# Finer hand-over of the first two activation slices to the tensor engine, and a later weight-split step before the feed-forward of layer 0

A Trainium2 kernel in raw Bass, reviewed for correctness before it was run.

## The reference

~~~python
import jax, jax.numpy as jnp
from jax import lax
import numpy as np
D_MODEL = 1024
BATCH = 1
SEQ = 256
DEPTH = 2
CHUNK = 64
Q_BLOCK = 128
EPS = 1e-6
N_MOD = 6
MLA_HEADS = 8
MLA_NOPE = 64
MLA_ROPE = 32
MLA_V = 64
Q_LORA = 256
KV_LORA = 128
ROPE_BASE = 10000.0
SB_HEADS = 8
SB_HEAD_DIM = 64
MLA_WIDTH = MLA_HEADS * MLA_V
SB_WIDTH = SB_HEADS * SB_HEAD_DIM
MIX_WIDTH = MLA_WIDTH + SB_WIDTH
IN_COLS = Q_LORA + KV_LORA + MLA_ROPE + 3 * SB_WIDTH
SPLIT_POINTS = (Q_LORA, Q_LORA + KV_LORA, Q_LORA + KV_LORA + MLA_ROPE,
                Q_LORA + KV_LORA + MLA_ROPE + SB_WIDTH,
                Q_LORA + KV_LORA + MLA_ROPE + 2 * SB_WIDTH)
D_FF = 2560
N_EXPERTS = 8
TOP_K = 2
D_FF_EXPERT = 3584
N_DENSE = (DEPTH + 1) // 2
N_MOE = DEPTH // 2
kernel_name = 'hymba_mla_stickbreaking_moe_adaln_chunk_causal'
def rms_norm(x, g):
    xf = x.astype(jnp.float32)
    y = xf * lax.rsqrt(jnp.mean(xf * xf, axis=-1, keepdims=True) + EPS)
    return (y * g.astype(jnp.float32)).astype(x.dtype)
def apply_rotary(x, cos, sin):
    half = x.shape[-1] // 2
    x1, x2 = x[..., :half], x[..., half:]
    cos = cos.astype(x.dtype)
    sin = sin.astype(x.dtype)
    return jnp.concatenate([x1 * cos - x2 * sin, x2 * cos + x1 * sin], axis=-1)
def swiglu(x, w_gate, w_up, w_down):
    return (jax.nn.silu(x @ w_gate) * (x @ w_up)) @ w_down
def sweep_query_blocks(q, block_fn):
    b, h, s, dq = q.shape
    nb = s // Q_BLOCK
    qb = jnp.moveaxis(q.reshape(b, h, nb, Q_BLOCK, dq), 2, 0)
    out = lax.map(lambda args: block_fn(args[0], args[1]), (qb, jnp.arange(nb)))
    return jnp.moveaxis(out, 0, 2).reshape(b, h, s, out.shape[-1])
def mla_attention(q, k, v):
    scale = (MLA_NOPE + MLA_ROPE) ** -0.5
    key_chunk = jnp.arange(k.shape[2]) // CHUNK
    def block(qblk, i):
        q_chunk = (i * Q_BLOCK + jnp.arange(Q_BLOCK)) // CHUNK
        allowed = key_chunk[None, :] <= q_chunk[:, None]
        logits = jnp.einsum('bhqd,bhkd->bhqk', qblk, k,
                            preferred_element_type=jnp.float32) * scale
        logits = jnp.where(allowed, logits, -jnp.inf)
        p = jax.nn.softmax(logits, axis=-1)
        return jnp.einsum('bhqk,bhkd->bhqd', p.astype(v.dtype), v)
    return sweep_query_blocks(q, block)
def stick_breaking_attention(q, k, v):
    scale = SB_HEAD_DIM ** -0.5
    key_idx = jnp.arange(k.shape[2])
    def block(qblk, i):
        q_idx = i * Q_BLOCK + jnp.arange(Q_BLOCK)
        strict = key_idx[None, :] < q_idx[:, None]
        z = jnp.einsum('bhqd,bhkd->bhqk', qblk, k,
                       preferred_element_type=jnp.float32) * scale
        log_keep = jnp.where(strict, jax.nn.log_sigmoid(-z), 0.0)
        key_axis = log_keep.ndim - 1
        log_stick = lax.cumsum(log_keep, axis=key_axis, reverse=True) - log_keep
        a = jnp.where(strict, jnp.exp(jax.nn.log_sigmoid(z) + log_stick), 0.0)
        return jnp.einsum('bhqk,bhkd->bhqd', a.astype(v.dtype), v)
    return sweep_query_blocks(q, block)
def token_mixer(h, cos, sin, w_in, g_q_lat, w_uq, g_kv_lat, w_ukv, g_grp_mla, g_grp_sb, w_out):
    b, s, _ = h.shape
    proj = h @ w_in
    c_q, c_kv, k_rope, q_sb, k_sb, v_sb = jnp.split(proj, SPLIT_POINTS, axis=-1)
    q = (rms_norm(c_q, g_q_lat) @ w_uq).reshape(b, s, MLA_HEADS, MLA_NOPE + MLA_ROPE)
    q_nope = q[..., :MLA_NOPE]
    q_rope = apply_rotary(q[..., MLA_NOPE:], cos[:, :, None, :], sin[:, :, None, :])
    kv = (rms_norm(c_kv, g_kv_lat) @ w_ukv).reshape(b, s, MLA_HEADS, MLA_NOPE + MLA_V)
    k_nope, v_mla = kv[..., :MLA_NOPE], kv[..., MLA_NOPE:]
    k_rope = apply_rotary(k_rope, cos, sin)
    q_mla = jnp.concatenate([q_nope, q_rope], axis=-1)
    k_mla = jnp.concatenate(
        [k_nope, jnp.broadcast_to(k_rope[:, :, None, :], (b, s, MLA_HEADS, MLA_ROPE))], axis=-1)
    o_mla = mla_attention(q_mla.transpose(0, 2, 1, 3), k_mla.transpose(0, 2, 1, 3),
                          v_mla.transpose(0, 2, 1, 3))
    o_mla = o_mla.transpose(0, 2, 1, 3).reshape(b, s, MLA_WIDTH)
    def heads(t):
        return t.reshape(b, s, SB_HEADS, SB_HEAD_DIM).transpose(0, 2, 1, 3)
    o_sb = stick_breaking_attention(heads(q_sb), heads(k_sb), heads(v_sb))
    o_sb = o_sb.transpose(0, 2, 1, 3).reshape(b, s, SB_WIDTH)
    merged = jnp.concatenate([rms_norm(o_mla, g_grp_mla), rms_norm(o_sb, g_grp_sb)], axis=-1)
    return merged @ w_out
def moe_swiglu(h, w_router, b_router, w_gate, w_up, w_down):
    b, s, d = h.shape
    t = h.reshape(b * s, d)
    logits = (t @ w_router + b_router).astype(jnp.float32)
    top_vals, top_idx = lax.top_k(logits, TOP_K)
    top_w = jax.nn.softmax(top_vals, axis=-1)
    combine = jnp.sum(jax.nn.one_hot(top_idx, N_EXPERTS, dtype=jnp.float32) * top_w[..., None],
                      axis=1).astype(t.dtype)
    out = jnp.zeros_like(t)
    for e in range(N_EXPERTS):
        out = out + combine[:, e:e + 1] * swiglu(t, w_gate[e], w_up[e], w_down[e])
    return out.reshape(b, s, d)
def setup_inputs(seed: int = 0) -> dict:
    key = jax.random.key(seed)
    ks = jax.random.split(key, 24)
    f32 = jnp.float32
    def nrm(k, shape, scale):
        return jax.random.normal(k, shape, f32) * scale
    def gain(k, shape):
        return 1.0 + 0.1 * jax.random.normal(k, shape, f32)
    offset = jax.random.randint(ks[2], (BATCH, 1), 0, 64) * CHUNK
    positions = (offset + jnp.arange(SEQ, dtype=jnp.int32)[None, :]).astype(jnp.int32)
    return {
        'x': nrm(ks[0], (BATCH, SEQ, D_MODEL), 1.0),
        'c': nrm(ks[1], (BATCH, D_MODEL), 1.0),
        'positions': positions,
        'w_ada': nrm(ks[3], (DEPTH, D_MODEL, N_MOD * D_MODEL), 0.5 * D_MODEL ** -0.5),
        'b_ada': nrm(ks[4], (DEPTH, N_MOD * D_MODEL), 0.02),
        'g_mix': gain(ks[5], (DEPTH, D_MODEL)),
        'g_ffn': gain(ks[6], (DEPTH, D_MODEL)),
        'w_in': nrm(ks[7], (DEPTH, D_MODEL, IN_COLS), D_MODEL ** -0.5),
        'g_q_lat': gain(ks[8], (DEPTH, Q_LORA)),
        'w_uq': nrm(ks[9], (DEPTH, Q_LORA, MLA_HEADS * (MLA_NOPE + MLA_ROPE)), Q_LORA ** -0.5),
        'g_kv_lat': gain(ks[10], (DEPTH, KV_LORA)),
        'w_ukv': nrm(ks[11], (DEPTH, KV_LORA, MLA_HEADS * (MLA_NOPE + MLA_V)), KV_LORA ** -0.5),
        'g_grp_mla': gain(ks[12], (DEPTH, MLA_WIDTH)),
        'g_grp_sb': gain(ks[13], (DEPTH, SB_WIDTH)),
        'w_out': nrm(ks[14], (DEPTH, MIX_WIDTH, D_MODEL), MIX_WIDTH ** -0.5),
        'w_ff_gate': nrm(ks[15], (N_DENSE, D_MODEL, D_FF), D_MODEL ** -0.5),
        'w_ff_up': nrm(ks[16], (N_DENSE, D_MODEL, D_FF), D_MODEL ** -0.5),
        'w_ff_down': nrm(ks[17], (N_DENSE, D_FF, D_MODEL), D_FF ** -0.5),
        'w_router': nrm(ks[18], (N_MOE, D_MODEL, N_EXPERTS), D_MODEL ** -0.5),
        'b_router': nrm(ks[19], (N_MOE, N_EXPERTS), 0.01),
        'w_ex_gate': nrm(ks[20], (N_MOE, N_EXPERTS, D_MODEL, D_FF_EXPERT), D_MODEL ** -0.5),
        'w_ex_up': nrm(ks[21], (N_MOE, N_EXPERTS, D_MODEL, D_FF_EXPERT), D_MODEL ** -0.5),
        'w_ex_down': nrm(ks[22], (N_MOE, N_EXPERTS, D_FF_EXPERT, D_MODEL), D_FF_EXPERT ** -0.5),
        'g_final': gain(ks[23], (D_MODEL,)),
    }
def reference(x, c, positions, w_ada, b_ada, g_mix, g_ffn, w_in, g_q_lat, w_uq, g_kv_lat,
              w_ukv, g_grp_mla, g_grp_sb, w_out, w_ff_gate, w_ff_up, w_ff_down, w_router,
              b_router, w_ex_gate, w_ex_up, w_ex_down, g_final):
    half = MLA_ROPE // 2
    inv_freq = ROPE_BASE ** (-jnp.arange(half, dtype=jnp.float32) / half)
    ang = positions.astype(jnp.float32)[..., None] * inv_freq
    cos, sin = jnp.cos(ang), jnp.sin(ang)
    c_act = jax.nn.silu(c)
    for layer in range(DEPTH):
        mod = c_act @ w_ada[layer] + b_ada[layer]
        shift_m, scale_m, gate_m, shift_f, scale_f, gate_f = [
            m[:, None, :] for m in jnp.split(mod, N_MOD, axis=-1)]
        h = rms_norm(x, g_mix[layer]) * (1.0 + scale_m) + shift_m
        mixed = token_mixer(h, cos, sin, w_in[layer], g_q_lat[layer], w_uq[layer],
                            g_kv_lat[layer], w_ukv[layer], g_grp_mla[layer], g_grp_sb[layer],
                            w_out[layer])
        x = x + gate_m * mixed
        h = rms_norm(x, g_ffn[layer]) * (1.0 + scale_f) + shift_f
        if layer % 2 == 0:
            i = layer // 2
            y = swiglu(h, w_ff_gate[i], w_ff_up[i], w_ff_down[i])
        else:
            i = layer // 2
            y = moe_swiglu(h, w_router[i], b_router[i], w_ex_gate[i], w_ex_up[i], w_ex_down[i])
        x = x + gate_f * y
    return rms_norm(x, g_final)
_drawn_inputs = setup_inputs
def setup_inputs(seed=0):
    import zlib
    import numpy as np
    out = dict(_drawn_inputs(seed))
    spreads = {}
    factors = {'g_q_lat': 3.918, 'b_router': 7.861}
    for name, (base, spread) in spreads.items():
        noise = np.random.default_rng([zlib.crc32(name.encode()), seed]).standard_normal(out[name].shape)
        drawn = base * np.exp(spread * noise) if base else spread * noise
        out[name] = __import__('jax').numpy.asarray(drawn.astype(out[name].dtype))
    for name, factor in factors.items():
        out[name] = (out[name] * factor).astype(out[name].dtype)
    return out
~~~

## The kernel before

This version passed the check below.

Parts that the change does not touch are left out, as marked.

~~~python
import math
from contextlib import ExitStack
from itertools import islice
import numpy as np
import concourse.bass as bass
from concourse import mybir
ALU = mybir.AluOpType
ACT = mybir.ActivationFunctionType
AX = mybir.AxisListType
F32 = mybir.dt.float32
F32R = mybir.dt.float32r
I32 = mybir.dt.int32
U32 = mybir.dt.uint32
P = 128
EPS = 1e-6
CHUNK = 64
MASKED = -1e30
ROPE_BASE = 10000.0
EXP_LN = "natural_log_exp_and_others"
ABSENT = 4096.0
RAW = 7
HALF = 64
SPLIT = 3
PAIR_SPLIT = 5
UNIT = 2048
TURN = (6.28125, float(np.float32(0.0019350051879882812)), float(2 * np.pi - 6.28125 - 0.0019350051879882812))
ROUND = 12582912.0
PI_IN = 3.1415925
def trunk_kernel(nc, x_in, c_in, positions, w_ada, b_ada, g_mix, g_ffn, w_in, g_q_lat, w_uq, g_kv_lat,
                 w_ukv, g_grp_mla, g_grp_sb, w_out, w_ff_gate, w_ff_up, w_ff_down, w_router, b_router,
                 w_ex_gate, w_ex_up, w_ex_down, g_final, out):
    L, D, _ = w_ada.shape
    T = x_in.shape[1]
    G = T // P
    KD = D // P
    QL, KVL = g_q_lat.shape[1], g_kv_lat.shape[1]
    MW, SW = g_grp_mla.shape[1], g_grp_sb.shape[1]
    HD = 64
    H = SW // HD
    QW = w_uq.shape[2] // H
    RO = QW - HD
    RH = RO // 2
    LAT = QL + KVL + RO
    FF = w_ff_gate.shape[2]
    E, FE = w_ex_gate.shape[1], w_ex_gate.shape[3]
    FC, EC = FF // 512, FE // 512
# ... lines 47 to 49 left out
    POOL_SUMS = [(0, 6), (0, 7), (0, 8), (1, 10), (1, 11)]
# ... lines 51 to 80 left out
    IN_FF = range(10, 20)
    ada_units = [(l, c, half) for l, c in chunks for half in range(2)]
    FF_FIRST = 3
# ... lines 84 to 154 left out
    for n, s in enumerate(stream):
        split_at[n] = counts[s[3]]
        counts[s[3]] += 1
    sums_of_dve = [r for r, c in enumerate(chunks) if c not in POOL_SUMS]
    units_of = {use: [n for n, s in enumerate(stream) if s[3] == use] for use in counts}
    S0 = counts["split"]
    NU = len(order)
# ... lines 162 to 165 left out
    PAIRS = E // 2
    COLS = 6
# ... lines 168 to 174 left out
    PU = len(pair_order)
    pair_at = {u: j for j, u in enumerate(pair_order)}
    LAST = EC - 1
    SEL_L, SEL_S = 1, 2
# ... lines 179 to 183 left out
    with ExitStack() as ctx:
        def sb(name, shape, dt=F32, where=None):
            return (where or ctx).enter_context(nc.sbuf_tensor(name, shape, dt))
        def sem(name):
            return ctx.enter_context(nc.semaphore(name))
        bank = [ctx.enter_context(nc.psum_tensor(f"bank{i}", [P, 512], F32)) for i in range(8)]
# ... lines 190 to 214 left out
        late.close()
        h_hi = sb("h_hi", [P, KD, T], F32R)
        h_lo = sb("h_lo", [P, KD, T], F32R)
        ident = sb("ident", [P, P])
        ones = sb("ones", [P, P])
# ... lines 220 to 329 left out
        sq_done = sem("sq_done"); var_done = sem("var_done"); rstd_done = sem("rstd_done"); y_done = sem("y_done")
        h_tp = sem("h_tp"); hf_done = sem("hf_done"); h_done = sem("h_done")
        lat_done = sem("lat_done"); vsb_done = sem("vsb_done"); qk_done = sem("qk_done")
        z_ready = sem("z_ready"); zm_done = sem("zm_done"); ln_done = sem("ln_done"); keep_done = sem("keep_done")
# ... lines 334 to 364 left out
        ONE_LAYER = 3
# ... lines 366 to 374 left out
        def _(sp):
            def wait_freed(old):
                use, count = stream[old][3], split_at[old] + 1
                if use == "split":
                    sp.wait_ge(lo_done, count)
                elif use == "pe":
                    sp.wait_ge(plain_used, count)
                elif use == "dve":
                    sp.wait_ge(vec_used, count)
                else:
# ... lines 385 to 417 left out
            def load_expert_unit(n, kind, c, half, e):
                slot = n % RAW
                if kind == "down":
                    r0 = c * 512 + half * 256
                    src = w_ex_down[0, bass.ds(e, 1), r0:r0 + 256, :].rearrange("o (p k) n -> p (o k) n", p=P)
                    dst = raw[:, slot, :].rearrange("p (k n) -> p k n", k=2)
                else:
                    w = w_ex_gate if kind == "gate" else w_ex_up
                    src = w[0, bass.ds(e, 1), half * 512:(half + 1) * 512, c * 512:(c + 1) * 512].rearrange(
                        "o (k p) n -> p (o k) n", p=P)
                    dst = raw[:, slot, :].rearrange("p (k n) -> p k n", k=4)
                sp.dma_start(dst, src).then_inc(unit_in[slot], 16)
            def load_pair(done, of_l, of_s, first=False):
                at_s = []
                for j, (who, kind, c, half) in enumerate(pair_order):
                    if who == "S" and not at_s:
                        at_s.append(of_s())
                    if first and j < RAW:
# ... lines 436 to 462 left out
        def _(pool):
            n = 0
            for t in (ident, from_here, before, chunked, strict, ones, slot_no):
                if t is slot_no:
                    pool.iota(t[:, :], pattern=[[1, P]], base=0, channel_multiplier=0,
                              allow_small_or_imprecise_dtypes=True).then_inc(pool_own, 1)
# ... lines 469 to 498 left out
            for i in range(2):
                for j, part in enumerate(TURN):
                    src = ang[:, :, :] if j == 0 else rest[:, i, :, :]
                    then(pool.tensor_scalar(trig[:, 0, :, :], turns[:, i, :, :], -part, None, ALU.mult))
                    then(pool.tensor_tensor(rest[:, i, :, :], trig[:, 0, :, :], src, ALU.add))
            then(pool.tensor_scalar(rest[:, 1, :, :], rest[:, 1, :, :], float(np.pi / 2), None, ALU.add))
            pool.tensor_scalar(rest[:, :, :, :], rest[:, :, :, :], PI_IN, -PI_IN, ALU.min, ALU.max).then_inc(angles, 1)
# ... lines 506 to 532 left out
        def _(act_e):
            own = [0]
            def link(ins):
                ins.then_inc(act_own, 1)
                own[0] += 1
                act_e.wait_ge(act_own, own[0])
            def hi(s):
                n = units_of["split"][s]
                words = stream[n][1] * stream[n][2]
# ... lines 542 to 549 left out
            def evacuate(m, dst, gain, shift, ks=KD):
                for k in range(ks):
                    if k % 2 == 0:
                        act_e.wait_ge(h_tp, 4 * m + k // 2 + 1)
                    src = bank[k // 2][:, (k % 2) * T:(k % 2 + 1) * T]
                    if shift is None:
                        act_e.activation(dst[:, k, :], src, ACT.Copy, scale=gain(k)).then_inc(hf_done, 1)
                    else:
                        act_e.activation(dst[:, k, :], src, ACT.Identity, bias=shift(k), scale=gain(k)).then_inc(hf_done, 1)
            def hi_of(n, dst, raw_at, used_at):
                act_e.wait_ge(unit_in[(N0 + n) % RAW], raw_at)
# ... lines 561 to 568 left out
            for l in range(L):
# ... lines 570 to 575 left out
                else:
                    hi(s); s += 1
                    hi(s); s += 1
                for g in range(G):
                    if l > 0:
# ... lines 581 to 583 left out
                if l == 0:
                    hi(s); s += 1
                    act_e.wait_ge(h_tp, 4)
                    for j in range(2, 4):
# ... lines 588 to 590 left out
                    for k in range(4):
                        act_e.activation(hf[:, k, :], bank[k // 2][:, (k % 2) * T:(k % 2 + 1) * T], ACT.Identity,
                                         bias=scol(0)(k), scale=gcol(0)(k)).then_inc(hf_done, 1)
                    hi(s); s += 1
                    act_e.wait_ge(angles, 1)
                    act_e.activation(trig[:, :, :, :], rest[:, :, :, :], ACT.Sin).then_inc(trig_done, 1)
                    act_e.preload_act_table_set(EXP_LN)
                    for _ in range(3):
                        hi(s); s += 1
                    act_e.wait_ge(late_rows, 2)
                    act_e.wait_ge(mod_done, 2)
                    for k in range(4, KD):
                        act_e.activation(hf[:, k, :], hf[:, k, :], ACT.Identity,
                                         bias=scol(0)(k), scale=gcol(0)(k)).then_inc(hf_done, 1)
                    for _ in range(2):
                        hi(s); s += 1
                    act_e.wait_ge(trig2, 4)
                else:
                    act_e.wait_ge(mod_done, 4 * l + 2)
                    evacuate(m, hf, gcol(0), scol(0))
                    for _ in range(3):
                        hi(s); s += 1
                def out_of_psum(i):
                    act_e.wait_ge(split_used, ends["q" if i < 2 else "k", l])
# ... lines 615 to 626 left out
                if l == 1:
                    hi(s); s += 1
                rstd_of(4 * l + 1, 4)
                act_e.wait_ge(split_used, ends["v", l])
                for g in range(G):
                    act_e.activation(v_sb[:, g, :], bank[2 + g][:, :], ACT.Copy).then_inc(vsb_done, 1)
                for _ in range(1 if l == 0 else 2):
                    hi(s); s += 1
                act_e.wait_ge(lat_tp, 2 * l + 2)
                for b in range(3):
                    col = 8 + 2 * l + b if b < 2 else 12 + l
                    src = bank[0][:, b * T:(b + 1) * T] if b < 2 else bank[1][:, 0:T]
                    act_e.activation(lat_t[:, b, :], src, ACT.Copy, scale=cols2[:, col:col + 1]).then_inc(latt_done, 1)
                out_of_psum(0)
                out_of_psum(1)
                act_e.wait_ge(plain_used, ends["uq", l])
                for g in range(G):
# ... lines 644 to 646 left out
                    act_e.activation(q_tok[:, g, 5:8, :], bank[bq + 1][:, 0:3 * QW].rearrange("p (h c) -> p h c", c=QW),
                                     ACT.Copy, scale=float(QW) ** -0.5).then_inc(qtok_done, 1)
                hi(s); s += 1
                if l == 0:
                    out_of_psum(2)
# ... lines 652 to 658 left out
                if l == 1:
                    hi(s); s += 1
                    out_of_psum(2)
                    out_of_psum(3)
                for i in range(0, 8, 2):
                    act_e.wait_ge(qk_tp, 8 * l + i + 1)
                    dst = (q_t if i < 4 else k_t)[:, 2 * (i % 4):2 * (i % 4) + 2, :]
                    act_e.activation(dst, bank[(4 + i) % 8][0:QW, :].rearrange("p (h t) -> p h t", t=T),
                                     ACT.Copy).then_inc(qt_act, 1)
                hi(s); s += 1
                for i in range(6 + 2):
                    if i < 6:
# ... lines 671 to 676 left out
                        link(act_e.activation(kb, kb, ACT.Exp, scale=-1.0))
                        act_e.activation(kb, kb, ACT.Ln, bias=1.0).then_inc(ln_done, 1)
                        act_e.wait_ge(max_done, t + 1)
                        heads = 4 if i < 2 else 2
                        w = 512 // heads
                        c0 = 4 * i if i < 2 else H + 2 * (i - 2)
                        for h in range(heads):
                            pr = probs[:, i % 2, h * w:(h + 1) * w]
                            act_e.activation(pr, pr, ACT.Exp, bias=neg_max[:, c0 + h:c0 + h + 1],
                                             accum_out=sums[:, c0 + h:c0 + h + 1]).then_inc(p_done, 1)
                    if i >= 2:
                        j = i - 2
                        t = 6 * l + j
                        act_e.wait_ge(w_done, t + 1)
                        if j >= 2:
                            act_e.wait_ge(pv_done, t - 1)
                        act_e.activation(sticks[:, j % 2, :], zm[:, j % 3, :], ACT.Exp).then_inc(stick_done, 1)
                    if (l, i) == (0, 6):
                        hi(s); s += 1
                act_e.wait_ge(stick_done, 6 * (l + 1))
                for i in range(2):
                    for k in range(4 * i, 4 * i + 4):
                        if k % 2 == 0:
                            act_e.wait_ge(h_tp, 4 * (m + 1) + k // 2 + 1)
                        gain = 14 + 4 * l + k if k < 4 else 22 + 4 * l + k - 4
                        act_e.activation(hf[:, k, :], bank[k // 2][:, (k % 2) * T:(k % 2 + 1) * T], ACT.Copy,
                                         scale=cols2[:, gain:gain + 1]).then_inc(hf_done, 1)
                    for g in range(G):
                        junk = (q_sbt if g == 0 else k_sbt)[:, 2 * i:2 * i + 2, :]
                        act_e.activation(junk, y[:, g, i * 512:(i + 1) * 512].rearrange("p (a b) -> p a b", a=2),
                                         ACT.Square, accum_out=squares[:, 2 * g + i:2 * g + i + 1]).then_inc(sq_done, 1)
                rstd_of(4 * l + 2, 4)
                hi(s); s += 1
                def first_parts(c):
                    act_e.wait_ge(split_used, ends["out", l, c] - 1)
                    act_e.wait_ge(rstd_done, 4 * l + 3)
                    for g in range(G):
                        act_e.activation((probs if c == 0 else probs_t)[:, g, :], bank[4 * (1 - c) + g][:, :], ACT.Copy,
                                         scale=rstd[:, 2 * g:2 * g + 1]).then_inc(first_part, 1)
                first_parts(0)
                if l == 0:
                    hi(s); s += 1
                first_parts(1)
                if l == 0:
                    for _ in range(2):
                        hi(s); s += 1
                for g in range(G):
                    act_e.wait_ge(x_done, 8 * l + 3 + g)
                    act_e.activation(y[:, g, :], x[:, g, :], ACT.Square, accum_out=squares[:, g:g + 1]).then_inc(sq_done, 1)
                rstd_of(4 * l + 3, G)
                if l == 1:
                    pair_hi_of(0, 0)
                act_e.wait_ge(mod_done, 4 * l + 4)
                evacuate(m + 2, hfn if l == 0 else hfm, gcol(1), scol(1), KD if l == 0 else KD - 2)
                if l == 0:
                    for j, (kind, c, half) in enumerate(ff_order):
                        if j >= FF_FIRST:
                            hi(s); s += 1
                        if (kind, half) == ("up", 1):
                            act_e.wait_ge(split_used, ends["gate", c])
                            if c > 0:
                                act_e.wait_ge(a_done, 2 * c)
                            for i in range(2):
                                act_e.activation(act[:, 2 * i:2 * i + 2, :], bank[i][:, :].rearrange("p (k t) -> p k t", t=T),
                                                 ACT.Silu).then_inc(silu_done, 1)
            def modulated_rows(of):
                for i in of:
                    g, half = i // 2, i % 2
                    act_e.wait_ge(ym_tp, i + 1)
                    act_e.activation(y[:, g, half * 512:(half + 1) * 512], bank[i][:, :], ACT.Copy).then_inc(ym_done, 1)
            pair_hi_of(0, 1)
            modulated_rows(range(4))
            act_e.wait_ge(rd_done, 1)
            act_e.activation(tw[:, :, 1], tw[:, :, 0], ACT.Exp).then_inc(re_done, 1)
            def weighted_rows():
                for i in range(2):
                    act_e.activation(ye_hi[:, i * 512:(i + 1) * 512], bank[4 + i][:, :], ACT.Copy,
                                     scale=w_slot[:, 0:1]).then_inc(yel_done, 1)
                for i in range(2):
                    act_e.activation(ys_hi[:, i * 512:(i + 1) * 512], bank[6 + i][:, :], ACT.Copy,
                                     scale=w_slot[:, 1:2]).then_inc(yes_done, 1)
            def evacuate_l(n, half):
                act_e.wait_ge(hgl_ready, n * 2 + (half + 1))
                act_e.activation(hg_hi[:, 4 * half:4 * half + 4, :],
                                 bank[3 * half][:, :].rearrange("p (k t) -> p k t", t=P), ACT.Copy).then_inc(hgl_high, 1)
            def evacuate_s(n):
                act_e.wait_ge(hgs_ready, n + 1)
                act_e.activation(gs_pack[:, :, 0:HALF], bank[3][:, :].rearrange("p (k t) -> p k t", t=HALF),
                                 ACT.Copy).then_inc(hgs_high, 1)
            def keep_selection(i, n, ready, dst, done):
                act_e.wait_ge(ready, n + 1)
                act_e.activation(dst[:, :], bank[0][:, 0:T], ACT.Copy).then_inc(done, 1)
                act_e.activation(w_slot[:, i:i + 1], bank[0][:, T:T + 1], ACT.Copy).then_inc(done, 1)
            def pair(p):
                def used(u):
# ... lines 772 to 858 left out
                    if (kind, half) == ("up", 1):
                        if c > 0:
                            high_t(c - 1)
                        used(("gate", c, 1))
                        act_e.activation(in_blocks(e_act[:, :]), by_row_pairs(bank[0][:, :]), ACT.Silu).then_inc(x_silu, 1)
                    if u == ("down", LAST, 0):
                        high_t(LAST)
            act_e.wait_ge(place_done, 1)
            more = act_e.value_load(full_i[0:1, 0:1])
            with act_e.If(more > P):
                with act_e.Fori(0, E) as q:
                    rest_of_expert(q)
                act_e.wait_ge(split_used, S0 + 2 * E * NU)
                rest_rows()
                act_e.wait_ge(x_added, 1)
            act_e.preload_act_table_set(EXP_LN)
            for g in range(G):
                act_e.wait_ge(fin_x, 2 * g + 2)
                act_e.activation(y[:, g, :], x[:, g, :], ACT.Square, accum_out=squares[:, g:g + 1]).then_inc(sq_done, 1)
            rstd_of(4 * L, G)
        @block.vector
        def _(dve):
            own = [0]
            def link(ins):
                ins.then_inc(dve_own, 1)
                own[0] += 1
                dve.wait_ge(dve_own, own[0])
            def lo(s):
                n = units_of["split"][s]
                words = stream[n][1] * stream[n][2]
                dve.wait_ge(hi_done, s + 1)
                dve.tensor_tensor(w_lo[:, s % SPLIT, 0:words], raw[:, n % RAW, 0:words],
                                  w_hi[:, s % SPLIT, 0:words].bitcast(F32), ALU.subtract).then_inc(lo_done, 1)
            nsq = [0]
            def variance(cols):
                nsq[0] += cols[-1][1]
                dve.wait_ge(sq_done, nsq[0])
                for i, (a, b, w) in enumerate(cols):
                    ins = dve.tensor_scalar(squares[:, a:b], squares[:, a:b], 1.0 / w, EPS, ALU.mult, ALU.add)
                    if i + 1 < len(cols):
                        link(ins)
                ins.then_inc(var_done, 1)
            def split_operand(m, src, parts=range(4)):
                for j in parts:
                    dve.wait_ge(hf_done, 8 * m + 2 * j + 2)
                    part = slice(2 * j, 2 * j + 2)
                    dve.tensor_copy(h_hi[:, part, :], src[:, part, :]).then_inc(h_done, 1)
                    dve.wait_ge(h_done, 8 * m + 2 * j + 1)
                    dve.tensor_tensor(h_lo[:, part, :], src[:, part, :], h_hi[:, part, :].bitcast(F32),
                                      ALU.subtract).then_inc(h_done, 1)
            def normalise(norm):
                dve.wait_ge(rstd_done, norm + 1)
                for g in range(G):
                    dve.tensor_scalar(y[:, g, :], x[:, g, :], rstd[:, g:g + 1], None, ALU.mult).then_inc(y_done, 1)
            def first_mod(half, done):
                ks = slice(4 * half, 4 * half + 4)
                c0, c1 = 4 * half, KD + 4 * half
                at = bank[7][:, 0:16] if half == 0 else bank[0][:, LAT:LAT + 16]
                dve.tensor_tensor(mod[:, 0, 0, 0, ks], at[:, c0:c0 + 4], cols1[:, c0:c0 + 4], ALU.add).then_inc(done, 1)
                link(dve.tensor_tensor(modt[:, 0, ks], at[:, c1:c1 + 4], cols1[:, c1:c1 + 4], ALU.add))
                dve.scalar_tensor_tensor(out=mod[:, 0, 0, 1, ks], in0=modt[:, 0, ks], scalar=1.0,
                                         in1=cols1[:, 96 + 4 * half:96 + 4 * half + 4], op0=ALU.add, op1=ALU.mult).then_inc(done, 1)
            def mod_shift(l, i, b, c0):
                p0 = l * 48 + 24 * i
                dve.tensor_tensor(mod[:, l, i, 0, :], bank[b][:, c0:c0 + KD], cols1[:, p0:p0 + KD], ALU.add).then_inc(mod_done, 1)
            def mod_gain(l, i, b, c0):
                p0 = l * 48 + 24 * i + KD
                gcol = 96 + 16 * i + 8 * l
                link(dve.tensor_tensor(modt[:, i, :], bank[b][:, c0:c0 + KD], cols1[:, p0:p0 + KD], ALU.add))
                dve.scalar_tensor_tensor(out=mod[:, l, i, 1, :], in0=modt[:, i, :], scalar=1.0,
                                         in1=cols1[:, gcol:gcol + KD], op0=ALU.add, op1=ALU.mult).then_inc(mod_done, 1)
            def gate_half(b, r, gate, half, bias, biases):
                dve.wait_ge(crossed, r + 1)
                dve.wait_ge(bias_in, 16 * biases)
                c = slice(half * 512, (half + 1) * 512)
                dve.tensor_tensor(gate[:, c], bias, bank[b][:, :], ALU.add).then_inc(gate_done, 1)
            vec = [0]
            def sum_unit():
                n = units_of["dve"][vec[0]]
                r, half = sums_of_dve[vec[0] // 2], vec[0] % 2
                vec[0] += 1
                w = unit_view(n)
                unit_wait(dve, n)
                if r not in IN_FF:
                    dst = ring_sum[:, r % 2, :]
                    if r >= 2 and half == 0:
                        dve.wait_ge(crossed, r - 1)
                else:
                    dst = ff_sum[:, r - IN_FF.start, :]
                for k in range(4):
                    ck = cols2[:, 4 * half + k:4 * half + k + 1]
                    if half == 0 and k == 0:
# ... lines 951 to 980 left out
            for l in range(L):
                m = ONE_LAYER * l
                RM = 4 if l == 0 else IN_FF.stop
# ... lines 984 to 1070 left out
                for i in range(6 + 2):
# ... lines 1072 to 1078 left out
                    if i >= 2:
# ... lines 1080 to 1082 left out
                        dve.tensor_tensor(zm[:, j % 3, :], zm[:, j % 3, :], bank[1][:, :],
                                          ALU.subtract).then_inc(w_done, 1)
                    if i < 6:
                        t = 6 * l + i
# ... lines 1087 to 1158 left out
                if l == 0:
# ... lines 1160 to 1163 left out
                    def gated_ff(c):
# ... lines 1165 to 1173 left out
                        dve.tensor_tensor(a_lo[:, c % 2, :, :], act[:, :, :], a_hi[:, c % 2, :, :].bitcast(F32),
                                          ALU.subtract).then_inc(a_done, 1)
                    for j, (kind, c, half) in enumerate(ff_order):
                        if j >= FF_FIRST:
# ... lines 1178 to 1189 left out
                    add_gated(gate_f, (ends["down", FC - 1],) * 2, {0: 3, 1: 4, 2: 5},
                              lambda i: act[:, 2 * i:2 * i + 2, :].rearrange("p a t -> p (a t)"))
            def lo_of(n, hi, lo, hi_at):
                dve.wait_ge(hi_done, hi_at)
                dve.tensor_tensor(lo, raw[:, (N0 + n) % RAW, :], hi.bitcast(F32), ALU.subtract).then_inc(lo_done, 1)
            def pair_lo_of(p, j):
                i = (p * PU + j) % PAIR_SPLIT
# ... lines 1197 to 1211 left out
            for g in range(G):
                ins = dve.max_index(topi[:, g, :], top[:, g, :], logits[:, g, :])
                own[0] += 1
                ins.then_inc(dve_own, 1)
            dve.tensor_tensor(tw[:, :, 0], top[:, :, 1], top[:, :, 0], ALU.subtract).then_inc(rd_done, 1)
            dve.wait_ge(dve_own, own[0])
            link(dve.tensor_copy(topf[:, :, :], topi[:, :, :]))
# ... lines 1219 to 1298 left out
            def weighted_low_rows(n):
                for i in range(2):
                    c = slice(i * 512, (i + 1) * 512)
                    dve.wait_ge(yel_done, n * 2 + (i + 1))
                    dve.scalar_tensor_tensor(out=ye_lo[:, c], in0=bank[4 + i][:, :], scalar=w_slot[:, 0:1],
                                             in1=ye_hi[:, c].bitcast(F32), op0=ALU.mult, op1=ALU.subtract).then_inc(yll_done, 1)
                for i in range(2):
                    c = slice(i * 512, (i + 1) * 512)
                    dve.wait_ge(yes_done, n * 2 + (i + 1))
                    dve.scalar_tensor_tensor(out=ys_lo[:, c], in0=bank[6 + i][:, :], scalar=w_slot[:, 1:2],
                                             in1=ys_hi[:, c].bitcast(F32), op0=ALU.mult, op1=ALU.subtract).then_inc(yls_done, 1)
            def split_l(n, half):
                dve.wait_ge(hgl_high, n * 2 + (half + 1))
                part = slice(4 * half, 4 * half + 4)
                dve.tensor_tensor(hg_lo[:, part, :], bank[3 * half][:, :].rearrange("p (k t) -> p k t", t=P),
                                  hg_hi[:, part, :].bitcast(F32), ALU.subtract).then_inc(hgl_done, 1)
            def split_s(n):
                dve.wait_ge(hgs_high, n + 1)
                dve.tensor_tensor(gs_pack[:, :, HALF:P], bank[3][:, :].rearrange("p (k t) -> p k t", t=HALF),
                                  gs_pack[:, :, 0:HALF].bitcast(F32), ALU.subtract).then_inc(hgs_done, 1)
            def add_rows(n):
                for i in range(4):
# ... lines 1321 to 1327 left out
            def pair(p):
# ... lines 1329 to 1332 left out
                def low_l(c):
                    dve.wait_ge(ehi_done, p * EC + (c + 1))
                    dve.tensor_tensor(e_lo[:, :, :], bank[1][:, :].rearrange("p (k t) -> p k t", t=P),
                                      e_hi[:, :, :].bitcast(F32), ALU.subtract).then_inc(elo_done, 1)
                def gated_s(c):
                    dve.wait_ge(fsilu, p * EC + (c + 1))
# ... lines 1339 to 1344 left out
                    dve.wait_ge(fhi_done, p * EC + (c + 1))
                    dve.tensor_tensor(l, f_act[:, :, :], h.bitcast(F32), ALU.subtract).then_inc(flo_done, 1)
                for j, u in enumerate(pair_order):
                    who, kind, c, half = u
# ... lines 1349 to 1404 left out
            def rest_low_rows(n):
                for i in range(2):
                    c = slice(i * 512, (i + 1) * 512)
                    dve.wait_ge(x_ye, n * 2 + (i + 1))
                    dve.tensor_tensor(ye_lo[:, c], bank[4 + i][:, :], ye_hi[:, c].bitcast(F32),
                                      ALU.subtract).then_inc(x_yl, 1)
            def rest_add_rows(n):
                for i in range(4):
# ... lines 1413 to 1417 left out
            def rest_of_expert(q):
# ... lines 1419 to 1424 left out
                def low_t(c):
                    dve.wait_ge(x_ehi, q * EC + (c + 1))
                    dve.tensor_tensor(e_lo[:, :, :], bank[2][:, :].rearrange("p (k t) -> p k t", t=P),
                                      e_hi[:, :, :].bitcast(F32), ALU.subtract).then_inc(x_elo, 1)
                for j, u in enumerate(order):
                    kind, c, half = u
                    lo_of(j, w_hi[:, j % SPLIT, :], w_lo[:, j % SPLIT, :], q * NU + (S0 + E * NU + j + 1))
                    if u == ("gate", 0, 0):
                        for i in range(2):
                            dve.wait_ge(x_high, q * 2 + (i + 1))
                            part = slice(4 * i, 4 * i + 4)
                            dve.tensor_tensor(hg_lo[:, part, :], bank[6 + i][:, :].rearrange("p (k t) -> p k t", t=P),
                                              hg_hi[:, part, :].bitcast(F32), ALU.subtract).then_inc(x_hg, 1)
                    if u == ("gate", 0, 1):
                        rest_low_rows(q)
# ... lines 1440 to 1480 left out
        def _(pe):
            mm = pe.matmul
            def product(o, lh, ll, rh, rl, first, last):
                mm(o, lh, rh, start=first, stop=False, skip_group_check=True)
                mm(o, lh, rl, start=False, stop=False, skip_group_check=True)
                return mm(o, ll, rh, start=False, stop=last, skip_group_check=True)
            plain = [0]
            def plain_unit():
                n = units_of["pe"][plain[0]]
                plain[0] += 1
                unit_wait(pe, n)
                return unit_view(n)
            def across(r, b, c0=None, fresh=True):
                if r in sums_of_dve:
                    pe.wait_ge(vec_used, 2 * sums_of_dve.index(r) + 2)
                    src = ff_sum[:, r - IN_FF.start, :] if r in IN_FF else ring_sum[:, r % 2, :]
                else:
                    i = POOL_SUMS.index(chunks[r])
                    pe.wait_ge(pool_sums, 8 * i + 8)
                    src = pool_sum[:, i, :]
                if c0 is None:
                    last = mm(bank[b][:, :], ones[:, :], src, start=True, stop=True)
                else:
                    for j in range(4):
                        last = mm(bank[b][:, c0 + j:c0 + j + 1], src[:, j * P:(j + 1) * P], ones[:, 0:1], start=fresh,
                                  stop=True, skip_group_check=True)
                last.then_inc(crossed, 1)
            s = [0]
            def split_unit():
                n = units_of["split"][s[0]]
                _, k, cols, _ = stream[n]
                sl = s[0] % SPLIT
                s[0] += 1
                pe.wait_ge(lo_done, s[0])
                f = lambda w: w[:, sl, 0:k * cols].rearrange("p (k n) -> p k n", k=k)
                return f(w_hi), f(w_lo)
            def transposes(m, ready):
                pe.wait_ge(y_done, ready)
                for j in range(4):
                    for a in range(2):
                        for g in range(G):
                            k = 2 * j + a
                            last = pe.transpose(bank[j][:, a * T + g * P:a * T + (g + 1) * P], y[:, g, k * P:(k + 1) * P],
                                                ident[:, :])
                    last.then_inc(h_tp, 1)
            def operand_slices(m, kk):
                if m is not None and kk % 2 == 0:
                    pe.wait_ge(h_done, 8 * m + kk + 2)
            def rows_product(banks, cols, m=None, by_group=False):
                for half in range(2):
                    wh, wl = split_unit()
                    for g in range(G):
                        for k in range(4):
                            kk = 4 * half + k
                            if g == 0:
                                operand_slices(m, kk)
                            last = product(bank[banks + g][:, 0:cols], h_hi[:, kk, g * P:(g + 1) * P],
                                           h_lo[:, kk, g * P:(g + 1) * P], wh[:, k, :], wl[:, k, :], kk == 0, kk == 7)
                        if by_group and (half, g) == (1, 0):
                            last.then_inc(quarter_done, 1)
                    last.then_inc(split_used, 1)
            def rows_half(banks, cols, half, m=None):
                wh, wl = split_unit()
                for g in range(G):
                    for k in range(4):
                        kk = 4 * half + k
                        if g == 0:
                            operand_slices(m, kk)
                        last = product(bank[banks + g][:, 0:cols], h_hi[:, kk, g * P:(g + 1) * P],
                                       h_lo[:, kk, g * P:(g + 1) * P], wh[:, k, :], wl[:, k, :], kk == 0, kk == 7)
                last.then_inc(split_used, 1)
            def columns_half(b0, half, m=None, between=None):
                wh, wl = split_unit()
                for j in range(4):
                    if j == 3 and between is not None:
                        between()
                    for k in range(4):
                        kk = 4 * half + k
                        if j == 0:
                            operand_slices(m, kk)
                        o = bank[b0 + j // 2][:, (j % 2) * T:(j % 2 + 1) * T]
                        js = slice(j * P, (j + 1) * P)
                        last = product(o, wh[:, k, js], wl[:, k, js], h_hi[:, kk, :], h_lo[:, kk, :],
                                       kk == 0 and j % 2 == 0, kk == 7)
                last.then_inc(split_used, 1)
            def columns_product(b0, m=None):
                columns_half(b0, 0, m)
                columns_half(b0, 1, m)
            pe.wait_ge(consts, 5)
            pe.wait_ge(c_silu, 1)
            pe.wait_ge(small_in, 16 * 8)
            pe.transpose(bank[0][:, 0:P], rows1[:, :], ident[:, :])
# ... lines 1573 to 1578 left out
            for l in range(L):
                m = ONE_LAYER * l
                RM = 4 if l == 0 else IN_FF.stop
# ... lines 1582 to 1644 left out
                for i in range(8):
                    src = q_tok if i < 4 else k_tok
                    if i == 0:
                        pe.wait_ge(qkrot_done, 6 * l + 4)
# ... lines 1649 to 1655 left out
                    for a in range(2):
                        for g in range(G):
                            last = pe.transpose(bank[(4 + i) % 8][0:QW, a * T + g * P:a * T + (g + 1) * P],
                                                src[:, g, 2 * (i % 4) + a, :], ident[:, :])
                    last.then_inc(qk_tp, 1)
                pe.wait_ge(qt_act, 4 * (l + 1))
# ... lines 1662 to 1748 left out
                def group_product(b, half, operand=None, by_group=False):
                    wh, wl = split_unit()
                    for g in range(G):
                        for k in range(4):
                            kk = 4 * half + k
                            if g == 0:
                                operand_slices(operand, kk)
                            last = product(bank[b + g][:, :], h_hi[:, kk, g * P:(g + 1) * P], h_lo[:, kk, g * P:(g + 1) * P],
                                           wh[:, k, :], wl[:, k, :], k == 0, k == 3)
                        if by_group and g == 0:
# ... lines 1759 to 1809 left out
            for k in range(KD):
                if k < KD - 2:
                    pe.wait_ge(hf_done, KD * (L * ONE_LAYER - 1) + k + 1)
                else:
                    pe.wait_ge(hfm_last, k - (KD - 2) + 1)
# ... lines 1815 to 1984 left out
            def rest_scatter(n):
                pe.wait_ge(x_yl, n * 2 + 2)
                pe.wait_ge(x_sw, n + 1)
                for i in range(4):
# ... lines 1989 to 1991 left out
                    for part in (ye_hi, ye_lo):
                        last = mm(bank[6 + i % 2][:, :], sel_t[:, g * P:(g + 1) * P], part[:, half * 512:(half + 1) * 512],
                                  start=part is ye_hi, stop=part is ye_lo, skip_group_check=True)
                    last.then_inc(x_sc, 1)
            def rest_of_expert(q):
# ... lines 1997 to 2059 left out
_INS = ["x", "c", "positions", "w_ada", "b_ada", "g_mix", "g_ffn", "w_in", "g_q_lat", "w_uq", "g_kv_lat", "w_ukv",
        "g_grp_mla", "g_grp_sb", "w_out", "w_ff_gate", "w_ff_up", "w_ff_down", "w_router", "b_router", "w_ex_gate",
        "w_ex_up", "w_ex_down", "g_final"]
def kernel(**inputs):
# ... lines 2064 to 2067 left out
    for name in _INS:
        a = np.ascontiguousarray(inputs[name])
        arrays[f"in_{name}"] = a
        args.append(nc.dram_tensor(f"in_{name}", a.shape, mybir.dt.from_np(a.dtype), kind="ExternalInput").ap())
    shape = inputs["x"].shape
    out = nc.dram_tensor("out_trunk", shape, F32, kind="ExternalOutput").ap()
# ... lines 2074 to 2077 left out
~~~

## The change

The tensor engine should start each projection sooner. `split_operand` now splits slices 0 and 1 of the normalised activations one at a time, and `operand_slices` waits for each separately, so the first matmuls can begin after one evacuated slice instead of two. The `h_done` arithmetic moves from 8 to 10 increments per operand. In layer 0 the third feed-forward weight rounding on ScalarE moves behind the squares and `rstd_of`, so that it no longer delays the norm.

~~~diff
--- before.py
+++ after.py
@@ -717,15 +717,16 @@
                 if l == 0:
                     hi(s); s += 1
                 first_parts(1)
                 if l == 0:
-                    for _ in range(2):
-                        hi(s); s += 1
+                    hi(s); s += 1
                 for g in range(G):
                     act_e.wait_ge(x_done, 8 * l + 3 + g)
                     act_e.activation(y[:, g, :], x[:, g, :], ACT.Square, accum_out=squares[:, g:g + 1]).then_inc(sq_done, 1)
                 rstd_of(4 * l + 3, G)
-                if l == 1:
+                if l == 0:
+                    hi(s); s += 1
+                else:
                     pair_hi_of(0, 0)
                 act_e.wait_ge(mod_done, 4 * l + 4)
                 evacuate(m + 2, hfn if l == 0 else hfm, gcol(1), scol(1), KD if l == 0 else KD - 2)
                 if l == 0:
@@ -899,12 +900,20 @@
                         link(ins)
                 ins.then_inc(var_done, 1)
             def split_operand(m, src, parts=range(4)):
                 for j in parts:
+                    if j == 0:
+                        for k in range(2):
+                            dve.wait_ge(hf_done, 8 * m + k + 1)
+                            dve.tensor_copy(h_hi[:, k, :], src[:, k, :]).then_inc(h_done, 1)
+                            dve.wait_ge(h_done, 10 * m + 2 * k + 1)
+                            dve.tensor_tensor(h_lo[:, k, :], src[:, k, :], h_hi[:, k, :].bitcast(F32),
+                                              ALU.subtract).then_inc(h_done, 1)
+                        continue
                     dve.wait_ge(hf_done, 8 * m + 2 * j + 2)
                     part = slice(2 * j, 2 * j + 2)
                     dve.tensor_copy(h_hi[:, part, :], src[:, part, :]).then_inc(h_done, 1)
-                    dve.wait_ge(h_done, 8 * m + 2 * j + 1)
+                    dve.wait_ge(h_done, 10 * m + 2 * j + 3)
                     dve.tensor_tensor(h_lo[:, part, :], src[:, part, :], h_hi[:, part, :].bitcast(F32),
                                       ALU.subtract).then_inc(h_done, 1)
             def normalise(norm):
                 dve.wait_ge(rstd_done, norm + 1)
@@ -1523,10 +1532,12 @@
                             last = pe.transpose(bank[j][:, a * T + g * P:a * T + (g + 1) * P], y[:, g, k * P:(k + 1) * P],
                                                 ident[:, :])
                     last.then_inc(h_tp, 1)
             def operand_slices(m, kk):
-                if m is not None and kk % 2 == 0:
-                    pe.wait_ge(h_done, 8 * m + kk + 2)
+                if m is not None and kk < 2:
+                    pe.wait_ge(h_done, 10 * m + 2 * kk + 2)
+                elif m is not None and kk % 2 == 0:
+                    pe.wait_ge(h_done, 10 * m + kk + 4)
             def rows_product(banks, cols, m=None, by_group=False):
                 for half in range(2):
                     wh, wl = split_unit()
                     for g in range(G):
~~~

## The check

The check is the build for the chip, then a run in the instruction-level simulator with its race detector on. The run must end, and the outputs must be finite and agree with the reference within bounds. The ways it can end:

A. it passes
B. a data race: two accesses to the same memory (SBUF, PSUM or DRAM) that nothing orders, a PSUM bank conflict among them
C. a semaphore race: a wait that different increments can meet, or an increment or clear that is not ordered with a wait and can change what the wait sees
D. deadlock or hang: instructions wait on each other for ever, whether the build finds the cycle, the simulator stops, or the run times out
E. NaN or inf turns up in an output or on the way
F. wrong values: finite, but they differ from the reference by more than the check allows
G. a read of memory that was never written or still holds another tile's data, or an access out of bounds
H. the build refuses the kernel: no space, an operand or instruction that the hardware rules do not allow, or a check of the builder such as low-precision accumulation
I. the chip stops the program with an error

## The review, before the run

**`h_done` counts.** Per operand there are now 2 + 2 increments for k = 0, 1 and 2 for each of j = 1, 2, 3, which makes 10.
- VectorE waits: k=0 copies to 10m+1 and waits for `10 * m + 2 * k + 1` = 10m+1. k=1 waits for 10m+3. j=1, 2, 3 wait for 10m+5, +7, +9. All are exact.
- TensorE waits: kk=0 → 10m+2, kk=1 → 10m+4, kk=2 → 10m+6, kk=4 → 10m+8, kk=6 → 10m+10. Each equals the count after the matching `h_lo` write.
- The shown code has no other `h_done` wait. The router waits on `hf_done` and `hfm_last`, whose counts are unchanged.

**`h_hi`/`h_lo` reads.** The matmul for kk=1 has its own wait now. The calls under `g == 0` or `j == 0` cover the later groups. Safe.

**`h_hi` reuse.** `hf_done` 8m+1 follows `h_tp`, whose transposes come after the previous operand's matmuls in PE order. Safe where `evacuate` is used.

**PSUM banks 0 to 3.** This place deserves the least trust. `transposes` puts slices 2j and 2j+1 into `bank[j]`, and ScalarE drains those of bank 0 one by one from `bank[k // 2][:, (k % 2) * T:(k % 2 + 1) * T]`. The products then write the same banks again. Nothing shown makes PE wait on `hf_done` before a product, so the release of a bank rides on `h_done`.

Before the change, kk=0 waited for 8m+2. VectorE had then passed `wait_ge(hf_done, 8 * m + 2)`, so both halves of bank 0 were drained. The pair size matched the bank size.

Now kk=0 waits for 10m+2, which proves only `hf_done` ≥ 8m+1. ScalarE's read of slice 1 from `bank[0][:, T:2T]` may still be running. VectorE waits for that read only afterwards, in its k=1 trip, and PE does not see that until kk=1.

Which product comes first decides whether this hurts:
- Feed-forward: the SiLU reads the gate from `bank[i]`, i = 0, 1, so `columns_half` for the gate starts in bank 0. At kk=0, j=0 it writes columns 0:256 with `start=True` while ScalarE may read 256:512. The bytes are disjoint but the bank and quadrants are the same. The Trainium skill's PSUM page says any two engines on one bank and quadrant collide, even at disjoint columns.
- Input projection: `first_mod` reads `bank[0][:, LAT:LAT + 16]`, which suggests that the latent product occupies `bank[0][:, 0:416]`. Its first matmul would overwrite columns 256:416 of slice 1, a true write-after-read race.
- Output projection: `first_parts(0)` reads banks 4 and 5, so its first product appears to avoid the transposed banks.

The weight wait in `split_unit` closes this if the first unit's `lo` comes after slice 1 on VectorE or its `hi` after slice 1 on ScalarE. That is unlikely, because FF units 0 to 2 are prepared ahead of the feed-forward loop. Timing may usually hide the overlap: VectorE needs a copy and a subtract after slice 0, while ScalarE needs one activation. There is still no ordering edge. Bank 1 stays covered, since it is reached only after the kk=2 wait.

**Moved `hi(s)` in layer 0.** The total number of calls is the same, so `hi_done` order and `w_hi` slots hold. The risk is a cycle: if VectorE runs the matching `lo(s)` before the variance of norm 3, it waits for `hi_done` while ScalarE sits in `rstd_of` waiting for `var_done`. VectorE's order there is not shown. The layer 1 counterpart `pair_hi_of(0, 0)` already stands after `rstd_of`, which makes a compatible order plausible. The raw slot is held slightly longer, and with seven slots a stall on an earlier need looks unlikely.

**Shapes, types, numerics.** `h_hi[:, k, :]` and `src[:, k, :]` are [128, 256]. The same rounding and subtraction run on smaller pieces, so values do not change. No new memory is read unwritten.

Chances: A 20%, B 60%, C 2%, D 13%, E 1%, F 2%, G 1%, H 1%, I 0%.

Forecast: B

## The result

The version failed with a data race.

~~~text
PsumBankConflict: PSUM bank conflict (core 0): PE WRITE(bank0) and the earlier Activation READ(bank0) both use PSUM bank 0, partitions 0-31, and nothing orders them: the earlier instruction is Activation instruction #10 and engine PE is only synchronized with Activation instructions through #9. Two engines may not access one 2048-byte PSUM bank within the same 32-partition quadrant at the same time, reads included and whether or not their bytes overlap (here partitions 0-127 on Activation and 0-127 on PE): the bank is one single-ported RAM per partition and the hardware does not arbitrate. On trn2 the NEFF runs to completion and NRT reports TRAINIUM_NC_ERROR_TYPE_PSUM_COLLISION (NRT_EXEC_COMPLETED_WITH_ERR, code 1004), a colliding read can return corrupted data and a colliding Activation or DVE write is mostly dropped; measured for every pairing of a PE write, an Activation read or write and a DVE read or write in one block, clean across quadrants and across banks. Order the two with a semaphore wait, or put them on different banks. (neuron-cc's scheduler fences such pairs, in a pass concourse does not run; Tile serializes the accesses to each PSUM bank.)
Prior Instruction I-1716 : ACT Activation out=[dt.float32@hf_set+256:[[2048, 128], [1, 256]]] in=[dt.float32@bank0_set+256:[[512, 128], [1, 256]], dt.float32@mod_set+1:[[64, 128], [1, 1]], dt.float32@mod_set+9:[[64, 128], [1, 1]], 0] func=ActivationFunctionType.Identity  update:S[hf_done]++1
Current Instruction I-6536 :  PE Matmult wait:S[h_done]>=2 out=[dt.float32@bank0_set:[[512, 128], [1, 416]]] in=[dt.float32r@w_hi_set:[[6144, 128], [1, 416]], dt.float32r@h_hi_set:[[2048, 128], [1, 128]]] start_tensor_calc=True stop_tensor_calc=False tile_size=(128, 128) tile_position=(0, 0) 
~~~

## The repair

A later version passed the same check. Against the failing version:

~~~diff
--- before.py
+++ after.py
@@ -1528,18 +1528,19 @@
                 for j in range(4):
                     for a in range(2):
                         for g in range(G):
                             k = 2 * j + a
                             last = pe.transpose(bank[j][:, a * T + g * P:a * T + (g + 1) * P], y[:, g, k * P:(k + 1) * P],
                                                 ident[:, :])
                     last.then_inc(h_tp, 1)
             def operand_slices(m, kk):
                 if m is not None and kk < 2:
+                    pe.wait_ge(hf_done, 8 * m + 2)
                     pe.wait_ge(h_done, 10 * m + 2 * kk + 2)
                 elif m is not None and kk % 2 == 0:
                     pe.wait_ge(h_done, 10 * m + kk + 4)
             def rows_product(banks, cols, m=None, by_group=False):
                 for half in range(2):
                     wh, wl = split_unit()
                     for g in range(G):
                         for k in range(4):
                             kk = 4 * half + k
~~~

## Why

**The fault.** The change split an operand hand-over more finely than the PSUM bank whose release depended on it.

`transposes` puts slices 2j and 2j+1 of the normalised activations into `bank[j]`. With T = 256, slice 0 is in columns 0:256 of bank 0 and slice 1 in columns 256:512. ScalarE drains them with two instructions, each raising `hf_done` by one. The tensor engine then uses bank 0 again for the latent product. Its width is 256 + 128 + 32 = 416 columns.

**Before the change.** The first matmul waited for `h_done` ≥ 8m+2. VectorE raised that count only after `dve.wait_ge(hf_done, 8 * m + 2 * j + 2)` with j = 0, so both halves of bank 0 had been read. No printed line stated that the bank was free; the order came along with the operand wait.

**After the change.** With k = 0, VectorE waits for `hf_done` ≥ 8m+1, then copies and subtracts slice 0, and `h_done` reaches 10m+2. `operand_slices` lets kk = 0 start on that count. VectorE's wait for slice 1 comes in its next trip, and the tensor engine learns of it only at kk = 1.

**The message.** The prior instruction reads `bank0_set+256`, writes `hf_set+256`, and takes `mod_set+1` and `mod_set+9`. `mod` holds 64 words per partition, so these are the shift and gain of k = 1 in layer 0, first norm. It is therefore the second trip of `for k in range(4)` in the `l == 0` branch. The current instruction carries `wait:S[h_done]>=2`, which is 10·0 + 2, and writes 416 columns of bank 0 with `start_tensor_calc=True`. The two overlap in bytes as well, in columns 256:416. The tool finds the engines synchronised only through Activation #9, and the read is #10. The weight wait in `split_unit` therefore supplied no order here.

**The repair.** One line does the work: `pe.wait_ge(hf_done, 8 * m + 2)` under `kk < 2`. `hf_done` is raised by the draining activations themselves, and at 8m+2 slices 0 and 1 are both out of bank 0. This is a real ordering edge, so it cures the race. At kk = 1 it adds nothing, since it already held at kk = 0.

The finer split survives. The first matmul still need not wait for VectorE to split slice 1, only for ScalarE to evacuate it. Bank 1 needed no such line: in g = 0 the product passes kk = 2, whose wait implies `hf_done` ≥ 8m+4, before g = 1 writes bank 1.

**Unrelated lines.** The 10m arithmetic and the moved `hi(s)` in layer 0 are unchanged in the passing version, so neither had to be mended.

**Not settled.** The report names one pair only. Whether the feed-forward or output projection of the failing version would also have been reported is not shown. The repair sits in `operand_slices`, so every product that passes an operand number and begins at slice 0 now waits for bank 0 to be drained.

## On a chip

Yes, it can do harm: the Trainium skill's PSUM page says a tensor-engine write and a ScalarE read in one bank and quadrant at once raise PSUM_COLLISION and can corrupt the read, and the tool message says the same. By the code the bytes overlap too, in columns 256:416, so a late read of slice 1 could pick up latent products instead. How often the two would meet in time on a chip is not shown.

## The review in hindsight

The review was right. The deciding step was to ask what had been freeing bank 0 rather than only whether the operand counts matched: "Nothing shown makes PE wait on `hf_done` before a product, so the release of a bank rides on `h_done`." It then put in the numbers: "Now kk=0 waits for 10m+2, which proves only `hf_done` ≥ 8m+1." It also inferred the 416-column latent product in bank 0 from `first_mod` and named columns 256:416 as a true write-after-read, which the message's access patterns confirm.

One small flaw is the order of the candidates. The feed-forward product came first and the input projection second, though the input projection comes earlier in code order, has overlapping bytes, and was the one reported.

The 13% for a deadlock came from the moved `hi(s)`, with VectorE's order there left open. The later run passed with that line where the change put it.

## What to carry to other kernels

When a wait is made finer, list everything the old wait ordered, not only the operand it is named after. An operand semaphore may also have been the only thing that freed a PSUM bank. Where a bank is drained in several pieces over the same partitions, the next write by another engine to any column of it there must wait for the last piece, because trn2 forbids two engines on one bank and quadrant at once even at disjoint columns. Check that some wait before that write reaches the count raised by the last draining instruction; here a direct wait on `hf_done` did so and let the operand hand-over stay fine.
